# Moving the head-selector rounding step on the scalar engine from the last normalisation stage to the gated-delta input projections

A Trainium2 kernel in raw Bass, reviewed for correctness before it was run.

## The reference

~~~python
import math
import jax
import jax.numpy as jnp
from jax import lax
import numpy as np
D_MODEL = 1024
BATCH = 1
SEQ = 512
DEPTH = 1
DEC_BATCH = 1
DEC_SEQ = 32
PAST_LEN = 256
CHUNK = 64
REC_BLOCK = CHUNK // 4
HG_HEADS = 4
HG_DK = 128
HG_DV = 128
GDN_HEADS = 4
GDN_DK = 128
GDN_DV = 128
CONV_W = 4
D_FF = -(-(8 * D_MODEL) // (3 * 256)) * 256
N_MOD = 6
EPS = 1e-6
HG_QK = HG_HEADS * HG_DK
HG_V = HG_HEADS * HG_DV
GDN_QK = GDN_HEADS * GDN_DK
GDN_V = GDN_HEADS * GDN_DV
CONV_CH = 2 * GDN_QK + GDN_V
IN_SIZES = (HG_QK, HG_QK, HG_V, HG_V, GDN_QK, GDN_QK, GDN_V, GDN_HEADS, GDN_HEADS, GDN_V, D_MODEL, D_MODEL)
D_IN = 2 * HG_QK + 2 * HG_V + 2 * GDN_QK + 2 * GDN_V + 2 * GDN_HEADS + 2 * D_MODEL
kernel_name = "hybrid_hgrn2_gdn_streaming_step"
def rmsnorm(x, w):
    xf = x.astype(jnp.float32)
    y = xf * lax.rsqrt(jnp.mean(jnp.square(xf), axis=-1, keepdims=True) + EPS)
    return (y * w.astype(jnp.float32)).astype(x.dtype)
def l2norm(x):
    xf = x.astype(jnp.float32)
    return xf * lax.rsqrt(jnp.sum(jnp.square(xf), axis=-1, keepdims=True) + EPS)
def split_cols(a, sizes):
    out, start = [], 0
    for s in sizes:
        out.append(a[..., start:start + s])
        start += s
    return out
def to_blocks(a, n_blocks):
    B, T = a.shape[:2]
    pad = [(0, 0), (0, n_blocks * REC_BLOCK - T)] + [(0, 0)] * (a.ndim - 2)
    a = jnp.pad(a, pad).reshape((B, n_blocks, REC_BLOCK) + a.shape[2:])
    return jnp.moveaxis(a, (1, 3), (0, 2))
def from_blocks(o, T):
    n, B, H, L, d = o.shape
    return o.transpose(1, 0, 3, 2, 4).reshape(B, n * L, H, d)[:, :T]
def chunk_gla(q, k, v, log_f, s0):
    T = q.shape[1]
    n = -(-T // REC_BLOCK)
    incl = jnp.tril(jnp.ones((REC_BLOCK, REC_BLOCK), dtype=bool))
    blocks = tuple(to_blocks(a.astype(jnp.float32), n) for a in (q, k, v, log_f))
    def step(S, blk):
        qc, kc, vc, gc = blk
        G = jnp.cumsum(gc, axis=2)
        rel = jnp.exp(jnp.where(incl[:, :, None], G[:, :, :, None, :] - G[:, :, None, :, :], -jnp.inf))
        A = jnp.einsum("bhtd,bhsd,bhtsd->bhts", qc, kc, rel)
        o = jnp.einsum("bhtd,bhdv->bhtv", qc * jnp.exp(G), S) + jnp.einsum("bhts,bhsv->bhtv", A, vc)
        G_last = G[:, :, -1:, :]
        S = jnp.exp(G_last[:, :, 0, :, None]) * S + jnp.einsum("bhsd,bhsv->bhdv", kc * jnp.exp(G_last - G), vc)
        return S, o
    S, o = lax.scan(step, s0.astype(jnp.float32), blocks)
    return from_blocks(o, T), S
def chunk_gated_delta(q, k, v, log_a, beta, s0):
    T = q.shape[1]
    n = -(-T // REC_BLOCK)
    dv = v.shape[-1]
    incl = jnp.tril(jnp.ones((REC_BLOCK, REC_BLOCK), dtype=bool))
    strict = jnp.tril(jnp.ones((REC_BLOCK, REC_BLOCK), dtype=bool), -1)
    eye = jnp.eye(REC_BLOCK, dtype=jnp.float32)
    blocks = tuple(to_blocks(a.astype(jnp.float32), n) for a in (q, k, v, log_a, beta))
    def step(S, blk):
        qc, kc, vc, gc, bc = blk
        G = jnp.cumsum(gc, axis=-1)
        rel = jnp.exp(jnp.where(incl, G[..., :, None] - G[..., None, :], -jnp.inf))
        M = jnp.where(strict, bc[..., :, None] * rel * jnp.einsum("bhtd,bhsd->bhts", kc, kc), 0.0)
        rhs = jnp.concatenate([bc[..., None] * vc, (bc * jnp.exp(G))[..., None] * kc], axis=-1)
        sol = lax.linalg.triangular_solve(eye + M, rhs, left_side=True, lower=True, unit_diagonal=True)
        u = sol[..., :dv] - jnp.einsum("bhtd,bhdv->bhtv", sol[..., dv:], S)
        qk = jnp.einsum("bhtd,bhsd->bhts", qc, kc) * rel
        o = jnp.einsum("bhtd,bhdv->bhtv", qc * jnp.exp(G)[..., None], S) + jnp.einsum("bhts,bhsv->bhtv", qk, u)
        S = jnp.exp(G[..., -1])[..., None, None] * S + jnp.einsum(
            "bhsd,bhsv->bhdv", kc * jnp.exp(G[..., -1:] - G)[..., None], u)
        return S, o
    S, o = lax.scan(step, s0.astype(jnp.float32), blocks)
    return from_blocks(o, T), S
def causal_conv(u, buf, w):
    T = u.shape[1]
    ext = jnp.concatenate([buf.astype(u.dtype), u], axis=1)
    y = ext[:, 0:T] * w[0]
    for j in range(1, CONV_W):
        y = y + ext[:, j:j + T] * w[j]
    return jax.nn.silu(y), ext[:, -(CONV_W - 1):]
def mixer(h, lb, s_hg, s_gdn, s_conv, w_in, hg_norm, conv_w, a_log, dt_bias, gdn_norm, w_pa, w_pb, w_out):
    B, T, _ = h.shape
    proj = h @ w_in
    hq, hf, hi, hog, gq, gk, gv, ga, gb, gz, gate_a, gate_b = split_cols(proj, IN_SIZES)
    heads = lambda a, d: a.reshape(B, T, -1, d)
    hf = hf.astype(jnp.float32)
    lb = lb.astype(jnp.float32)
    log_f = jnp.logaddexp(jnp.log(lb), jnp.log1p(-lb) + jax.nn.log_sigmoid(hf))
    k_hg = (1.0 - lb) * jax.nn.sigmoid(-hf)
    o_hg, s_hg_new = chunk_gla(heads(hq.astype(jnp.float32), HG_DK) * HG_DK ** -0.5, heads(k_hg, HG_DK),
                               heads(hi, HG_DV), heads(log_f, HG_DK), s_hg)
    o_hg = rmsnorm(o_hg, hg_norm) * jax.nn.silu(heads(hog, HG_DV).astype(jnp.float32))
    conv_out, s_conv_new = causal_conv(jnp.concatenate([gq, gk, gv], axis=-1), s_conv, conv_w)
    cq, ck, cv = split_cols(conv_out, (GDN_QK, GDN_QK, GDN_V))
    q = l2norm(heads(cq, GDN_DK)) * GDN_DK ** -0.5
    k = l2norm(heads(ck, GDN_DK))
    v = heads(cv, GDN_DV)
    log_a = -jnp.exp(a_log.astype(jnp.float32)) * jax.nn.softplus(ga.astype(jnp.float32) + dt_bias.astype(jnp.float32))
    beta = jax.nn.sigmoid(gb.astype(jnp.float32))
    o_gdn, s_gdn_new = chunk_gated_delta(q, k, v, log_a, beta, s_gdn)
    o_gdn = rmsnorm(o_gdn, gdn_norm) * jax.nn.silu(heads(gz, GDN_DV).astype(jnp.float32))
    y_a = o_hg.reshape(B, T, HG_V).astype(h.dtype) @ w_pa
    y_b = o_gdn.reshape(B, T, GDN_V).astype(h.dtype) @ w_pb
    y = jax.nn.sigmoid(gate_a) * y_a + jax.nn.sigmoid(gate_b) * y_b
    return y @ w_out, s_hg_new, s_gdn_new, s_conv_new
def swiglu(h, w_up, w_down):
    gate, up = jnp.split(h @ w_up, 2, axis=-1)
    return (jax.nn.silu(gate) * up) @ w_down
def trunk(x, c, s_hg, s_gdn, s_conv, lbs, w_ada, b_ada, norm_mix, w_in, hg_norm, conv_w, gdn_a_log,
          gdn_dt_bias, gdn_norm, w_proj_a, w_proj_b, w_out, norm_ffn, w_up, w_down, final_norm):
    new_hg, new_gdn, new_conv = [], [], []
    for l in range(DEPTH):
        mod = jax.nn.silu(c) @ w_ada[l] + b_ada[l]
        sh1, sc1, g1, sh2, sc2, g2 = [m[:, None, :] for m in jnp.split(mod, N_MOD, axis=-1)]
        h = rmsnorm(x, norm_mix[l]) * (1.0 + sc1) + sh1
        y, hg, gd, cv = mixer(h, lbs[l], s_hg[l], s_gdn[l], s_conv[l], w_in[l], hg_norm[l], conv_w[l],
                              gdn_a_log[l], gdn_dt_bias[l], gdn_norm[l], w_proj_a[l], w_proj_b[l], w_out[l])
        x = x + g1 * y
        h = rmsnorm(x, norm_ffn[l]) * (1.0 + sc2) + sh2
        x = x + g2 * swiglu(h, w_up[l], w_down[l])
        new_hg.append(hg)
        new_gdn.append(gd)
        new_conv.append(cv)
    return rmsnorm(x, final_norm), jnp.stack(new_hg), jnp.stack(new_gdn), jnp.stack(new_conv)
def setup_inputs(seed: int = 0) -> dict:
    key = jax.random.key(seed)
    ks = jax.random.split(key, 24)
    nrm = lambda k, shape, scale: jax.random.normal(k, shape, jnp.float32) * scale
    dt = jnp.exp(jax.random.uniform(ks[15], (DEPTH, GDN_HEADS), jnp.float32, math.log(1e-3), math.log(1e-1)))
    return {
        "x_prompt": nrm(ks[0], (BATCH, SEQ, D_MODEL), 1.0),
        "x_sample": nrm(ks[1], (DEC_BATCH, DEC_SEQ, D_MODEL), 1.0),
        "state_hgrn": nrm(ks[2], (DEPTH, DEC_BATCH, HG_HEADS, HG_DK, HG_DV), 0.5),
        "state_gdn": nrm(ks[3], (DEPTH, DEC_BATCH, GDN_HEADS, GDN_DK, GDN_DV), 0.1),
        "state_conv": nrm(ks[4], (DEPTH, DEC_BATCH, CONV_W - 1, CONV_CH), 1.0),
        "c_prompt": nrm(ks[5], (BATCH, D_MODEL), 1.0),
        "c_sample": nrm(ks[6], (DEC_BATCH, D_MODEL), 1.0),
        "w_ada": nrm(ks[7], (DEPTH, D_MODEL, N_MOD * D_MODEL), 0.5 * D_MODEL ** -0.5),
        "b_ada": nrm(ks[8], (DEPTH, N_MOD * D_MODEL), 0.02),
        "norm_mix": 1.0 + nrm(ks[9], (DEPTH, D_MODEL), 0.02),
        "w_in": nrm(ks[10], (DEPTH, D_MODEL, D_IN), D_MODEL ** -0.5),
        "hg_lb": nrm(ks[11], (DEPTH, HG_QK), 1.0),
        "hg_norm": 1.0 + nrm(ks[12], (DEPTH, HG_DV), 0.02),
        "conv_w": nrm(ks[13], (DEPTH, CONV_W, CONV_CH), CONV_W ** -0.5),
        "gdn_a_log": jnp.log(jax.random.uniform(ks[14], (DEPTH, GDN_HEADS), jnp.float32, 1.0, 16.0)),
        "gdn_dt_bias": dt + jnp.log(-jnp.expm1(-dt)),
        "gdn_norm": 1.0 + nrm(ks[16], (DEPTH, GDN_DV), 0.02),
        "w_proj_a": nrm(ks[17], (DEPTH, HG_V, D_MODEL), HG_V ** -0.5),
        "w_proj_b": nrm(ks[18], (DEPTH, GDN_V, D_MODEL), GDN_V ** -0.5),
        "w_out": nrm(ks[19], (DEPTH, D_MODEL, D_MODEL), D_MODEL ** -0.5),
        "norm_ffn": 1.0 + nrm(ks[20], (DEPTH, D_MODEL), 0.02),
        "w_up": nrm(ks[21], (DEPTH, D_MODEL, 2 * D_FF), D_MODEL ** -0.5),
        "w_down": nrm(ks[22], (DEPTH, D_FF, D_MODEL), D_FF ** -0.5),
        "final_norm": 1.0 + nrm(ks[23], (D_MODEL,), 0.02),
    }
def reference(x_prompt, x_sample, state_hgrn, state_gdn, state_conv, c_prompt, c_sample, w_ada, b_ada,
              norm_mix, w_in, hg_lb, hg_norm, conv_w, gdn_a_log, gdn_dt_bias, gdn_norm, w_proj_a, w_proj_b,
              w_out, norm_ffn, w_up, w_down, final_norm):
    lbs = jnp.cumsum(jax.nn.softmax(hg_lb.astype(jnp.float32), axis=0), axis=0)
    lbs = lbs - lbs[0:1]
    weights = (w_ada, b_ada, norm_mix, w_in, hg_norm, conv_w, gdn_a_log, gdn_dt_bias, gdn_norm,
               w_proj_a, w_proj_b, w_out, norm_ffn, w_up, w_down, final_norm)
    B = x_prompt.shape[0]
    zero_hg = jnp.zeros((DEPTH, B, HG_HEADS, HG_DK, HG_DV), jnp.float32)
    zero_gdn = jnp.zeros((DEPTH, B, GDN_HEADS, GDN_DK, GDN_DV), jnp.float32)
    zero_conv = jnp.zeros((DEPTH, B, CONV_W - 1, CONV_CH), x_prompt.dtype)
    y_prompt, hg_p, gdn_p, conv_p = trunk(x_prompt, c_prompt, zero_hg, zero_gdn, zero_conv, lbs, *weights)
    y_sample, hg_s, gdn_s, conv_s = trunk(x_sample, c_sample, state_hgrn, state_gdn, state_conv, lbs, *weights)
    return (y_prompt, y_sample, hg_p, gdn_p, conv_p, hg_s, gdn_s, conv_s)
_drawn_inputs = setup_inputs
def setup_inputs(seed=0):
    import zlib
    import numpy as np
    out = dict(_drawn_inputs(seed))
    spreads = {}
    factors = {'state_hgrn': 4.965, 'hg_norm': 8.0, 'gdn_norm': 8.0, 'norm_ffn': 8.0, 'final_norm': 2.903}
    for name, (base, spread) in spreads.items():
        noise = np.random.default_rng([zlib.crc32(name.encode()), seed]).standard_normal(out[name].shape)
        drawn = base * np.exp(spread * noise) if base else spread * noise
        out[name] = jnp.asarray(drawn.astype(out[name].dtype))
    for name, factor in factors.items():
        out[name] = (out[name] * factor).astype(out[name].dtype)
    return out
~~~

## The kernel before

This version passed the check below.

Parts that the change does not touch are left out, as marked.

~~~python
from contextlib import ExitStack
import numpy as np
import concourse.bass as bass
from concourse import mybir
F32 = mybir.dt.float32
F32R = mybir.dt.float32r
U32 = mybir.dt.uint32
ALU = mybir.AluOpType
ACT = mybir.ActivationFunctionType
P = 128
D = 1024
KD = D // P
SEQ, DEC = 512, 32
TOK = SEQ + DEC
HALF = TOK // 2
QUARTER = TOK // 4
NH = 4
CONV_W = 4
D_FF = 2816
KF = D_FF // P
QUAD = 32
EPS = 1e-6
RAW = 4
LEVELS = 7
N_CHUNK = SEQ // P
CHUNKS = N_CHUNK + 1
FILLS = [(0, 1), (2, 3), (4,)]
QSCALE = float(P) ** -0.5
EARLY = 4
THIRDS = [range(0, 3), range(3, 6), range(6, KD)]
PACK = 2 * N_CHUNK
LAST_SMALL = 4
STAGES = 4
PLAIN = 4
PART = 10
KP = KD // 2
DOWN_K = (KF - PART) // 2
SUM_BY = {1: "pool", 2: "dve", 4: "dve", 3: "pool"}
SUM_ORDER = (1, 2, 4, 3)
SUM_USED = {1: 2, 2: 3, 4: 4, 3: 5}
READS = (0, 1, 2, 4)
PREPARED = ("g", 1, 2, 4, 3, "d")
FIRST_HI = (1, 2, "g", 4, 3, "d")
FIRST_LO = (1, 2, "g", 4, 3, "d")
T4, B11, NT1, NT2, B22, T3, B21 = range(7)
B12 = 7
NORMED = (B11, B12, B22, B21)
SUMMED = (NT1, NT2, T4)
ROUNDED = (B11, NT1, B22, NT2, T3, B21, T4)
PRODUCTS = (("g", B11), (1, NT1), (2, NT2), (4, B22), (3, T3), ("g", B21), ("d", T4))
SUMS_AT = 3
ADA_TILES = 4 * KD
HK = D // 2
BETWEEN = [
    (('g_x', 0, 0), 1), (('g_y', 0, 2), 1), (('g_y', 0, 4), 4), (('g_y', 0, 6), 2), (('g_u', 0, 0), 3),
    (('g_o', 0, 0), 4), (('g_u', 0, 1), 1), (('split_next', 'hf', (0, 0)), 3), (('g_u', 0, 2), 1), (('g_o', 0, 2), 2),
    (('g_u', 0, 3), 4), (('g_gram', 1, 1), 2), (('g_tok', 1), 2), (('g_x', 1, 0), 4),
    (('split_next', 'hq', (0, 0)), 2), (('g_y', 1, 1), 1), (('g_y', 1, 2), 4), (('split_next', 'hq', (0, 1)), 1),
    (('g_y', 1, 3), 1), (('split_next', 'hf', (1, 0)), 3), (('g_y', 1, 4), 1), (('g_y', 1, 5), 3),
    (('split_next', 'hf', (1, 1)), 1), (('g_y', 1, 6), 2), (('split_next', 'og', 4), 3), (('g_o', 1, 0), 4),
    (('g_u', 1, 1), 2), (('g_o', 1, 1), 1), (('split_next', 'og', 6), 1), (('g_o', 1, 2), 1),
    (('g_u', 1, 3), 3), (('h_diag', 0), 1), (('h_level', 0, 1), 2), (('h_level', 0, 2), 3),
    (('split_next', 'hq', (1, 0)), 2), (('h_level', 0, 6), 4), (('split_next', 'og', 1), 3), (('h_o', 0, 1), 4),
    (('h_o', 0, 2), 1), (('h_o', 0, 3), 1), (('split_next', 'og', 3), 1), (('o_scale', 7), 1),
    (('h_level', 1, 2), 1), (('h_level', 1, 4), 1), (('h_level', 1, 6), 1), (('h_o', 1, 0), 4),
    (('o_scale', 2), 2), (('job', 'gate', ('b', 3)), 1), (('evac', 'pa', 1), 1), (('evac', 'pa', 2), 1),
    (('evac', 'pa', 3), 1), (('job', 'gate', ('a', 5)), 1), (('job', 'gate', ('b', 5)), 2),
    (('split_lo', 'pa', 5), 6), (('evac', 'pb', 5), 1), (('job', 'gate', ('a', 6)), 1),
    (('job', 'gate', ('b', 6)), 1), (('split_lo', 'pa', 6), 4), (('job', 'gate', ('a', 7)), 1),
    (('job', 'gate', ('b', 7)), 1), (('split_lo', 'pa', 7), 5), (('evac', 'pb', 7), 1),
]
O_ORDER = [4, 5, 6, 7, 0, 1, 2, 3]
COL = dict(hq=0, hf=512, hi=1024, hog=1536, gq=2048, gk=2560, gv=3072, gagb=3584, gz=3592,
           gate_a=4104, gate_b=5128)
EXT = CONV_W - 1 + SEQ + CONV_W - 1 + DEC
ROW = TOK + 8
CO = EXT - (CONV_W - 1)
SMP = SEQ + CONV_W - 1
VA = dict(b_ada=0, conv_w=48)
VB = dict(norm_mix=0, norm_ffn=8, final=16, hg=24, gdn=25, c=26, conv_state=42)
NA, NB = 96, 78
def length(c):
    return P if c < N_CHUNK else DEC
class Job:
    def __init__(self, w, nk, src, k0, group, first, last, m=P, cols=None):
        self.w, self.nk, self.src, self.k0, self.group = w, nk, src, k0, group
        self.first, self.last, self.m, self.cols = first, last, m, cols or m
def make_plan(t):
    jobs, groups, plan, quicks = [], [], [], []
    def tile(w, c0, m=P):
        return w[:, c0:c0 + m].rearrange("(k p) m -> p k m", p=P)
    def add(kind, arg, parts):
        g = len(groups)
        for n, part in enumerate(parts):
            plan.append(("job", len(jobs)))
            plan.append(("half", len(jobs)))
            jobs.append(Job(group=g, first=(n == 0), last=(n == len(parts) - 1), **part))
        groups.append((kind, arg, len(jobs) - 1))
        plan.append(("evac", g))
    def proj(kind, arg, c0):
        add(kind, arg, [dict(w=tile(t["w_in"], c0), nk=KD, src="h", k0=0)])
    def do(name, *arg):
        plan.append((name, *arg))
    def gdn_inputs(pair):
        return [lambda name=name, slot=slot, h=h:
                proj("conv", (name, pair, h, slot + h), COL[name] + (2 * pair + h) * P)
                for name, slot in (("gk", 2), ("gq", 0), ("gv", 4)) for h in range(2)]
    def hg_inputs(name, pair):
        return [lambda h=h: proj(name, (pair, h), COL[name] + (2 * pair + h) * P) for h in range(2)]
    def parts_of(*work, fine=False):
        mark = len(plan)
        for w in work:
            w()
        parts, head = [], []
        for s in plan[mark:]:
            if s[0] in ("job", "half"):
                job = jobs[s[1]]
                if fine:
                    for q, ks in enumerate(THIRDS):
                        parts.append([3.0 * len(ks) / KD, head + [s if q == 0 else ("more", s[1], int(s[0] == "half"), q)]])
                        if q == 0 and s[0] == "half":
                            parts[-1][1].append(("split_next", s[1]))
                        head = []
                    continue
                parts.append([3.0 * job.nk / KD, head + [s]])
                head = []
            else:
                parts[-1][1].append(s)
        del plan[mark:]
        return parts
    def braid(a, b):
        out, j = [], 0
        for i, x in enumerate(a):
            out.append(x)
            while j < len(b) and (j + 1) * len(a) <= (i + 1) * len(b):
                out.append(b[j])
                j += 1
        return out + b[j:]
    NEED = dict(g_gram=1.6, g_tok=2.8, g_row=2.4, g_x=1.0, g_y=1.2, g_w=1.0, g_u=1.0, g_o=1.3, h_diag=2.2, h_level=2.5, h_k=2.0,
                h_o=1.3, g_norm=0.6, onorm=0.4)
    def need(step):
        name = step[0]
        if step in (("g_u", 0, N_CHUNK), ("g_bcast", 1)):
            return (0.0, 2.0)[name == "g_bcast"] * NEED["g_u"]
        if name in ("g_u", "g_o", "h_o") and step[2] in (0, N_CHUNK):
            return (0.0, 2.0)[step[2] == N_CHUNK] * NEED[name]
        return NEED.get(name, 0.0)
    def weave(steps, parts):
        whole, cost = sum(need(x) for x in steps), sum(p[0] for p in parts)
        wanted = given = 0.0
        left = list(parts)
        for x in steps:
            plan.append(x)
            wanted += need(x) * cost / whole
            while left and given + left[0][0] / 2 <= wanted:
                c, out = left.pop(0)
                given += c
                plan.extend(out)
        for c, out in left:
            plan.extend(out)
    def duo(*adds):
        mark = len(plan)
        for one in adds:
            one()
        steps = plan[mark:]
        del plan[mark:]
        plan.append(("duo", *[s[1] for s in steps if s[0] == "job"]))
        plan.extend(s for s in steps if s[0] not in ("job", "half"))
    for c in range(3):
        do("x_sq", c)
    do("x_first", 0)
    do("x_sq", 3)
    do("x_first", 1)
    do("x_sq", 4)
    do("vectors")
    do("x_first", 2)
    do("c_cols")
    do("x_first", 3)
    do("x_first", 4)
    GK0, GK1, GQ0, GQ1 = range(4)
    do("split", GK0)
    do("ada_rows", 0)
    do("ada_T", 0)
    do("h1", 0)
    do("ada_rows", 1)
    do("gab", 0)
    do("part", GK0, (0,))
    do("ada_T", 1)
    do("part", GK0, (1,))
    do("split", GK1)
    do("h1", 1)
    do("part", GK1, (0, 1))
    do("gab", 1)
    do("part", GK0, (2, 3))
    do("ada_rows", 2)
    do("part", GK1, (2,))
    do("ada_T", 2)
    do("part", GK1, (3,))
    do("h1", 2)
    do("ada_rows", 3)
    do("gab", 2)
    do("part", GK0, (4,))
    do("ada_T", 3)
    do("part", GK0, (5,))
    do("part", GK1, (4, 5))
    do("h1", 3)
    do("sel")
    do("gab", 3)
    do("part", GK0, (6, 7))
    do("split_hi", GQ0)
    do("part", GK1, (6, 7))
    def gdn_steps(pair, extra):
        s = [("g_gram", pair, 0), ("g_gram", pair, 1), ("g_tok", pair), ("g_row", pair)]
        for lv in range(LEVELS):
            s.append(("g_x", pair, lv))
            if lv:
                s.append(("g_y", pair, lv))
        s.append(("g_w", pair))
        tail = []
        for cs in ((0, 4), (1,), (2,), (3,)):
            spread = [("g_bcast", 1)] if pair == 0 and N_CHUNK in cs else []
            tail += [[("g_u", pair, c) for c in cs] + spread, [("g_o", pair, c) for c in cs]]
        return s + [x for both in braid(tail, extra) for x in both] + [("g_end", pair)]
    def hg_steps(pair):
        s = ([("conv_out",)] if pair == 0 else []) + [("h_diag", pair)]
        s += [("h_level", pair, lv) for lv in range(LEVELS)]
        s.append(("h_k", pair))
        s += [("h_o", pair, c) for c in (0, 4, 1, 2, 3)]
        s.append(("h_end", pair))
        return s
    def norm_steps(heads):
        return [(name, n) for n in heads for name in ("o_sq", "onorm")]
    def around(work, inside, after):
        first, *rest = parts_of(work)
        plan.extend(first[1])
        for x in inside:
            do(*x)
        for p in rest:
            plan.extend(p[1])
        for x in after:
            do(*x)
    gk0, gk1, gq0, gq1, gv0, gv1 = gdn_inputs(0)
    mark = len(plan)
    gk0()
    gk1()
    del plan[mark:]
    do("evac", 0)
    do("split_lo", GQ0)
    do("gab_sum")
    around(gq0, [("split_hi", GQ1), ("taps", 0, 0), ("taps", 0, 1), ("gab_rows",), ("split_lo", GQ1), ("evac", 1),
                 ("g_sp",), ("taps", 1, 0), ("taps", 1, 1), ("g_a",)], [])
    around(gq1, [("g_scan",), ("g_sq", 0, 2), ("g_sq", 0, 3), ("g_norm", 0, 2)], [("g_rows",), ("c_load",)])
    around(gv0, [("g_sq", 0, 0), ("g_norm", 0, 3)], [("g_bcast", 0)])
    around(gv1, [("g_sq", 0, 1), ("g_norm", 0, 0), ("g_rel", 0)], [])
    gk0, gk1, gq0, gq1, gv0, gv1 = gdn_inputs(1)
    around(gk0, [("g_norm", 0, 1)], [])
    ahead = [[("g_sq", 1, 2)], [("g_sq", 1, 3)], [("g_norm", 1, 2)], [("g_sq", 1, 0)], [("g_norm", 1, 3)], [],
             [("g_sq", 1, 1)], [("g_norm", 1, 0)], [("g_rel", 1)], [("g_norm", 1, 1)]]
    weave(gdn_steps(0, ahead), parts_of(gk1, gq0, gq1, gv0, gv1, *hg_inputs("hf", 0), fine=True))
    def og(n):
        return lambda: proj("og", n, COL["hog" if n < NH else "gz"] + n % NH * P)
    def hg_rest(pair):
        def second():
            mark = len(plan)
            hq0()
            plan.insert(mark + 1, ("h_v", pair))
        hq0, hq1 = hg_inputs("hq", pair)
        return [*hg_inputs("hi", pair), second, hq1]
    weave(gdn_steps(1, []),
          parts_of(*hg_rest(0), *hg_inputs("hf", 1), *[og(n) for n in range(NH, 2 * NH)], fine=True))
    weave(braid(hg_steps(0), norm_steps(range(NH, 2 * NH))),
          parts_of(*hg_rest(1), *[og(n) for n in range(NH)], fine=True))
    def gate(k, m):
        return lambda: proj("gate", (k, m), COL["gate_" + k] + m * P)
    weave(braid(hg_steps(1), norm_steps(range(2))),
          parts_of(*[gate(k, m) for m in range(EARLY - 1) for k in "ab"], fine=True))
    around(gate("a", EARLY - 1), norm_steps([2])[:1] + norm_steps([3])[:1], norm_steps([2])[1:] + norm_steps([3])[1:])
    for k, m, inside, after in (("b", EARLY - 1, O_ORDER[0:1], O_ORDER[1:3]), ("a", EARLY, O_ORDER[3:4], O_ORDER[4:6]),
                                ("b", EARLY, O_ORDER[6:7], O_ORDER[7:8])):
        around(gate(k, m), [("ogate", n) for n in inside], [])
        if m < EARLY:
            evac = plan.pop()
            plan.extend([("split_hi", len(jobs) + 1), evac, ("split_lo", len(jobs) + 1)])
        for n in after:
            do("ogate", n)
    for m in range(KD):
        if m > EARLY:
            gate("a", m)()
            gate("b", m)()
        at = max(n for n, x in enumerate(plan) if x[0] == "evac")
        plan.insert(at, ("split_hi", len(jobs) + 1))
        do("split_lo", len(jobs) + 1)
        add("pb", m, [dict(w=tile(t["w_pb"], m * P), nk=NH, src="o", k0=NH)])
        add("pa", m, [dict(w=tile(t["w_pa"], m * P), nk=NH, src="o", k0=0)])
        if m == EARLY - 1:
            do("x_load")
    do("gain2")
    for m in range(KD):
        add("out", m, [dict(w=tile(t["w_out"], m * P), nk=KD, src="y", k0=0)])
    plan.insert(len(plan) - 1, ("split", len(jobs) + 1))
    def up(m):
        add("ffg", m, [dict(w=tile(t["w_up"], m * P), nk=KD, src="h2", k0=0)])
        add("ffu", m, [dict(w=tile(t["w_up"], D_FF + m * P), nk=KD, src="h2", k0=0)])
        do("up_mul", m)
    def quick(m):
        u = len(quicks)
        quicks.append((len(jobs), m))
        for c0 in (0, D_FF):
            jobs.append(Job(tile(t["w_up"], c0 + m * P), KD, "x7", 0, None, True, True))
        return u
    def prepare(u):
        return [("q_add", u, 1), ("q_hi", u, 1), ("q_add", u, 2), ("q_lo", u, 1), ("q_hi", u, 2), ("q_add", u, 4)], \
               [("q_hi", u, "g"), ("q_lo", u, 2), ("q_lo", u, "g"), ("q_hi", u, 4), ("q_add", u, 3)], \
               [("q_lo", u, 4), ("q_hi", u, 3), ("q_lo", u, 3), ("q_hi", u, "d"), ("q_lo", u, "d")]
    def quick_run(ms, rest):
        us = [quick(m) for m in ms]
        for u in us:
            nxt = u + 1 if u < us[-1] else None
            for p in range(len(PRODUCTS)):
                do("q_mul", u, p)
            if u == us[1]:
                do("q_read", u, 0)
            if u > us[0]:
                do("q_a", u - 1, 0)
                do("q_hi", u, "d")
                do("q_ahi", u - 1)
                do("q_lo", u, "d")
                do("q_alo", u - 1)
            if u != us[1]:
                do("q_read", u, 0)
            if u == us[0]:
                do("q_read", u, 1)
                plan.extend(rest)
            if nxt is None:
                do("split", len(jobs))
            else:
                do("q_hi", nxt, "g")
                do("q_lo", nxt, "g")
                do("q_add", nxt, 1)
            if u > us[0]:
                do("q_read", u, 1)
            if u == us[1]:
                do("q_read", u, 2)
            if nxt is not None:
                do("q_hi", nxt, 1)
            if u != us[1]:
                do("q_read", u, 2)
            if nxt is not None:
                do("q_add", nxt, 2)
                do("q_lo", nxt, 1)
                do("q_hi", nxt, 2)
            do("q_c12", u)
            if u == us[0]:
                do("q_read", u, 3)
            do("q_silu", u, 1)
            if nxt is not None:
                do("q_add", nxt, 4)
                do("q_hi", nxt, 4)
                do("q_lo", nxt, 2)
            if u > us[0]:
                do("q_read", u, 3)
            do("q_c22", u)
            do("q_a", u, 1)
            if nxt is not None:
                do("q_lo", nxt, 4)
                do("q_add", nxt, 3)
            do("q_c11", u)
            if nxt is not None:
                do("q_hi", nxt, 3)
                do("q_lo", nxt, 3)
            do("q_silu", u, 0)
        do("q_a", us[-1], 0)
        do("q_ahi", us[-1])
        do("q_alo", us[-1])
    def behind_step(step, *steps):
        at = plan.index(step) + 1
        plan[at:at] = steps
    u0 = len(jobs)
    for n in range(2):
        do("first_chunks", u0 + n)
    do("split", u0 + 2)
    do("sums")
    for b in NORMED:
        do("x_norm", b)
    for b in (B11, B12, B22):
        do("x_shift", b)
    mark = len(plan)
    duo(lambda: up(0))
    for m in range(1, PLAIN):
        up(m)
    evac = [s for s in plan[mark:] if s[0] == "evac"]
    rest = {n: [] for n in range(len(evac))}
    sums, high, low = prepare(0)
    rest[0] = [("x_hi", B11)]
    rest[1] = [("x_sum", NT2), ("x_lo", B11), ("up_mul", 0)]
    rest[2] = [("x_hi", NT1), ("x_shift", B21), ("x_sum", T3), ("x_lo", NT1), ("x_hi", B22)]
    rest[3] = [("up_mul", 1), ("x_hi", NT2), ("x_sum", T4), ("x_lo", B22), ("x_hi", T3)]
    rest[4] = [("x_hi", B21), ("x_lo", NT2), ("x_lo", T3), ("x_hi", T4)]
    rest[5] = [sums[0], ("up_mul", 2), sums[1], ("x_lo", B21), *sums[2:]]
    rest[6] = [*high, ("x_lo", T4), low[0]]
    del plan[mark:]
    plan.append(("duo", u0, u0 + 1))
    for n, one in enumerate(evac):
        i = u0 + n + 2
        if n >= 2:
            plan.extend([("job", u0 + n), ("half", u0 + n)])
        if n == 0:
            plan.extend([("split_hi", i + 1), one, ("x_sum", NT1), *rest[n]])
            continue
        ahead = n > 1 and n + 2 < len(evac)
        if ahead:
            plan.append(("split_hi", i))
        plan.append(one)
        if n + 2 < len(evac):
            plan.append(("split_lo", i))
        plan.extend(rest[n])
    quick_run(range(PLAIN, PART), [("up_mul", PLAIN - 1), *low[1:]])
    for m in range(KD):
        add("down_a", m, [dict(w=t["w_down"][k0 * P:(k0 + nk) * P, m * P:(m + 1) * P].rearrange("(k p) m -> p k m", p=P),
                               nk=nk, src="a", k0=k0) for k0, nk in ((0, PART // 2), (PART // 2, PART // 2))])
    sums, high, low = prepare(len(quicks))
    behind_step(("half", len(jobs) - 2), *sums)
    behind_step(("half", len(jobs) - 1), *high)
    plan.append(low[0])
    quick_run(range(PART, KF), low[1:])
    for m in range(KD):
        mark = len(plan)
        add("down", m, [dict(w=t["w_down"][k0 * P:(k0 + nk) * P, m * P:(m + 1) * P].rearrange("(k p) m -> p k m", p=P),
                             nk=nk, src="a", k0=k0) for k0, nk in ([(PART, DOWN_K), (PART + DOWN_K, DOWN_K)] if m < KD - 1 else
                                                [(PART, KD), (PART + KD, KF - PART - KD)])])
        if m < KD - 1:
            if m:
                plan.insert(mark + 3, ("y_t", m - 1))
            continue
        steps = plan[mark:]
        del plan[mark:]
        plan.extend(s for s in steps if s[0] == "job")
        plan.insert(mark + 1, ("y_t", m - 1))
        do("last", 0)
        first, *rest = [s for s in steps if s[0] == "half"]
        plan.append(first)
        do("tail", 0)
        plan.extend(rest)
    do("last", 1)
    do("tail", 1)
    cut = {s[1] for s in plan if s[0] == "more"}
    def behind(at, steps, stops):
        while plan[at][0] not in stops:
            x = plan[at]
            if x[0] == "evac" and "conv" in stops and groups[x[1]][0] == "conv":
                break
            at += 1
# ... lines 453 to 455 left out
    for g, x in enumerate(groups):
        if x[0] == "conv" and g > 1:
            at = plan.index(("evac", g)) + 1
            if x[2] in cut:
                stops = ("conv", "g_sq", "g_tok", "g_gram", "h_diag")
                at = behind(at, ("g_y", "g_u", "g_o"), stops)
                plan.insert(at, ("taps", g, 0))
# ... lines 463 to 468 left out
    for n in range(len(plan) - 1, -1, -1):
        if plan[n][0] in ("g_norm", "onorm"):
            stops = ("g_norm", "onorm", "g_rel", "g_gram", "ogate", "h_diag", "duo")
            woven = any(x[0] == "more" for x in plan[n - 12:n])
            at = behind(n + 1, ("g_u", "g_o", "h_level", "h_o"), stops) if woven else n + 1
            plan.insert(at, ("g_scale" if plan[n][0] == "g_norm" else "o_scale", *plan[n][1:]))
    def key(step):
        name = step[0]
# ... lines 477 to 495 left out
def bank_users(step):
    name, a = step[0], step[1:]
    n = len(FILLS)
    return {
        "vectors": ["dve"] * 2, "x_first": ["act", "dve"] if name == "x_first" and a[0] < N_CHUNK else ["act"], "sums": ["act"] * 2, "onorm": ["act"] * 2,
        "ada_rows": ["act"], "ada_T": ["dve", None, None] if name == "ada_T" and a[0] < STAGES - 1 else ["dve"],
        "gab": ["act"] if name == "gab" and a[0] == STAGES - 1 else [], "gab_sum": ["act"] * 2, "g_rows": ["dve"], "g_norm": ["act"] * 2, "g_bcast": ["act"] * n, "g_gram": ["dve"] * n,
        "g_tok": ["act"] * n + ["dve"] * n, "g_row": ["dve"] * n,
        "g_x": ["dve" if name == "g_x" and a[1] == 0 else "act"],
# ... lines 505 to 510 left out
GROUP_USER = dict(conv="act", hi="act", hq="act", hf="act", og="act",
                  gate="act", pa="dve", pb="dve", out="dve", ffg="dve", ffu="dve", down="dve", down_a="dve")
def build(nc, t, outs):
# ... lines 514 to 547 left out
    assert all(s[1] == i for i, s in enumerate(s for s in plan if s[0] == "evac"))
    sq_no = {n: sum(x[0] in ("g_sq", "o_sq") for x in plan[:n]) for n in range(len(plan))}
    ctx = ExitStack()
    with ctx:
        def sb(name, shape, dt=F32):
            return ctx.enter_context(nc.sbuf_tensor(name, shape, dt))
        def sem(name):
            return ctx.enter_context(nc.semaphore(name))
# ... lines 556 to 575 left out
        rn = sb("rn", [P, 2, TOK])
        sel = nc.alloc_sbuf_tensor_at("sel", [NH, NH, P], F32, offset=rn_at)
        sq_at = (nc.sbuf_base + 31) // 32 * 32
        sq = sb("sq", [P, 2, TOK])
# ... lines 580 to 609 left out
        S = at("rec", "S", [P, 3, 2, P])
        relT = at("rec", "relT", [P, CHUNKS, 2, P])
        N = at("rec", "N", [P, CHUNKS, 2, P], off=base + 0 * tile)
        PT = at("rec", "PT", [P, CHUNKS, 2, P], off=base + 1 * tile)
# ... lines 614 to 717 left out
        G = ctx.enter_context(nc.psum_tensor("G", [P, 2, 2, 512], F32))
        R = ctx.enter_context(nc.psum_tensor("R", [P, 4, 512], F32))
# ... lines 720 to 801 left out
        def fill_view(bank, cs, square=True):
            L = length(cs[0])
# ... lines 804 to 806 left out
        def feat_view(bank, cs):
            L = length(cs[0])
            return R[:, bank, 0:len(cs) * 2 * L].rearrange("p (c h t) -> p c h t", c=len(cs), h=2)
        def heads_view(slots, cs):
            L = length(cs[0])
# ... lines 812 to 829 left out
        PIECES = [(0, 0, slice(0, HALF), slice(0, HALF)),
                  (0, 1, slice(0, SEQ - HALF), slice(HALF, SEQ)),
                  (1, 1, slice(SEQ - HALF, HALF), slice(SEQ, TOK))]
        GROUPS = [slice(0, SEQ), slice(SEQ, TOK)]
        norms = {}
        for n, s in enumerate(plan):
            norms[n] = sum(dict(sums=1, onorm=1, g_norm=1).get(x[0], 0) for x in plan[:n])
        Y_ORDER = [("dve", 2), ("act", 3), ("dve", N_CHUNK), ("dve", 0), ("act", 1)]
        SPLIT = 2 * P
        Y_CUT = 3 * P
        TAIL = [range(2, CHUNKS), range(0, 2)]
        LAST = [(slice(SPLIT, TOK), [slice(SPLIT, SEQ), slice(SEQ, TOK)]), (slice(0, SPLIT), [slice(0, SPLIT)])]
        head_norms = {n: sum(dict(onorm=1, g_norm=1).get(x[0], 0) for x in plan[:n]) for n in range(len(plan))}
        last_bank = {n: first_fill[n] + len(bank_users(s)) - 1 for n, s in enumerate(plan)}
        def spot(*step):
            return plan.index(step)
        def joined(x, cs):
            L = length(cs[0])
# ... lines 848 to 867 left out
        for n, x in enumerate(plan):
            if x[0] in ("g_sq", "o_sq"):
                assert head_norms[n] >= sq_no[n] - 1, x
        def unit(name, pair):
# ... lines 872 to 906 left out
        def _(sp):
# ... lines 908 to 928 left out
            sp.dma_start(gab_sel[:, :, :], t["gate_select"]).then_inc(const_in, 16)
            sp.dma_start(sel[:, :, :], t["head_select"]).then_inc(const_in, 16)
            sp.dma_start(masks_c[:, :, :], t["level_masks_c"]).then_inc(const_in, 16)
            sp.wait_ge(fill_done, last_bank[spot("x_first", N_CHUNK)] + 1)
# ... lines 933 to 957 left out
        def _(pool):
# ... lines 959 to 973 left out
            for n, step in enumerate(plan):
                name = step[0]
                if name == "c_load":
                    pool.wait_ge(fill_done, last_bank[n - 1] + 1)
                    pool.wait_ge(row_lo, 2)
# ... lines 979 to 1040 left out
        def _(act):
# ... lines 1042 to 1096 left out
            def chunk_pieces(dst, square, feat=False):
                out = []
                for cs in FILLS:
                    L = length(cs[0])
# ... lines 1101 to 1108 left out
            for n, step in enumerate(plan):
# ... lines 1110 to 1189 left out
                elif name == "c_cols":
# ... lines 1191 to 1194 left out
                    act.activation(c_cols[:, :, 0:2], vT[:, NA + VB["c"]:NA + VB["c"] + 2 * KD]
                                   .rearrange("p (g k) -> p k g", g=2), ACT.Silu).then_inc(c_sig, 1)
                elif name in ("sums", "onorm", "g_norm"):
                    rnorm(n, dict(sums=D, onorm=P, g_norm=1)[name])
                elif name == "c_silu":
                    act.wait_ge(c_in, 64)
                    loaded[0] = "silu"
                    act.activation(c_first[:, :, :], c_first[:, :, :], ACT.Silu).then_inc(c_part_ready, 1)
                    act.activation(c_part[:, :, :], c_part[:, :, :], ACT.Silu).then_inc(c_part_ready, 1)
                elif name == "sel":
                    act.wait_ge(pad_zero, 2)
                    act.wait_ge(ones_set, 1)
                    act.wait_ge(const_in, 48)
                    act.activation(sel_r[0:NH, :, :], sel[:, :, :], ACT.Copy)
                    act.activation(sel_r[QUAD:QUAD + NH, :, :], sel[:, :, :], ACT.Copy).then_inc(sel_ready, 1)
                elif name == "ada_rows":
                    read_banks(n, 0, [(ada_rows[:, a[0] % 2, :], lambda b: R[:, b, 0:P])])
# ... lines 1212 to 1235 left out
                elif name == "g_a":
# ... lines 1237 to 1241 left out
                    act.activation(row_parts[0:NH, 0, :], rows[:, 0, :], ACT.Copy).then_inc(row_hi, 1)
                elif name == "g_rows":
                    act.wait_ge(pg_ready, 1)
                    act.activation(row_parts[0:NH, 1, :], rows[:, 3, :], ACT.Copy).then_inc(row_hi, 1)
                elif name == "g_sq":
                    if seen["conv"] in (conv_no[a] + 1, 12):
                        conv_silu()
# ... lines 1249 to 1406 left out
        def _(dve):
# ... lines 1408 to 1473 left out
            for n, step in enumerate(plan):
# ... lines 1475 to 1645 left out
                elif name == "taps":
# ... lines 1647 to 1659 left out
                    dve.scalar_tensor_tensor(cy[:, :], ext[:, 3:3 + CO], w[3], cy[:, :], ALU.mult, ALU.add).then_inc(cy_ready, 1)
                elif name == "g_scan":
                    dve.wait_ge(a_ready, 1)
                    for c in range(CHUNKS):
# ... lines 1664 to 1667 left out
                    dve.tensor_tensor(row_parts[QUAD:QUAD + NH, 0, :], rows[:, 0, :], row_parts[0:NH, 0, :].bitcast(F32),
                                      ALU.subtract).then_inc(row_lo, 1)
                elif name == "g_rows":
                    dve.wait_ge(row_hi, 2)
                    dve.tensor_tensor(row_parts[QUAD:QUAD + NH, 1, :], rows[:, 3, :], row_parts[0:NH, 1, :].bitcast(F32),
# ... lines 1673 to 1687 left out
                    link(ins)
                elif name == "g_sq":
                    pair, k = a
                    dve.wait_ge(conv_ready, conv_no[pair, k] + 1)
# ... lines 1692 to 1695 left out
                elif name == "g_scale":
                    pair, k = a
                    x = inp[:, pair, k, :]
                    r_ = rnorm(spot("g_norm", *a))
                    dve.scalar_tensor_tensor(x, x, QSCALE if k < 2 else 1.0, r_, ALU.mult, ALU.mult)\
                        .then_inc(rn_used, 1)
                elif name == "g_rel":
                    pair = a[0]
                    wait_bank(dve, last_bank[spot("g_bcast", pair)])
                    for c in range(CHUNKS):
                        L = length(c)
# ... lines 1707 to 1710 left out
                elif name == "g_gram":
                    pair = a[0]
                    for k, cs in enumerate(FILLS if a[1] == 0 else []):
                        b = bank(n, k)
                        L = length(cs[0])
# ... lines 1716 to 1722 left out
                    for k, cs in enumerate(FILLS if a[1] == 1 else []):
                        b = bank(n, k)
                        L = length(cs[0])
# ... lines 1726 to 1768 left out
                elif name == "g_u":
                    pair, c = a
                    L = length(c)
# ... lines 1772 to 1866 left out
                elif name == "tail":
                    dve.wait_ge(tok_rn, a[0] + 1)
                    wait_bank(dve, last_bank[spot("y_t", KD - 2)])
                    for c in TAIL[a[0]][::2]:
                        L = length(c)
# ... lines 1872 to 1947 left out
        def _(pe):
# ... lines 1949 to 1999 left out
            for n, step in enumerate(plan):
# ... lines 2001 to 2122 left out
                elif name == "tail":
# ... lines 2124 to 2134 left out
                    if turn == 0:
                        fill(n, 2, [tr(lambda b: R[0:DEC, b, 0:P], y[:, SEQ:TOK])])
                elif name in ("g_norm", "onorm"):
                    pe.wait_ge(sq_ready, head_norms[n] + 1)
                    j = head_norms[n] % 2
                    if name == "onorm":
                        sums_of_parts(n, sq_hi[:, j, :], sq_lo[:, j, :])
                    else:
                        sums_of(n, 0, sq[:, j, :])
                elif name == "g_rows":
                    pe.wait_ge(pg_ready, 1)
                    fill(n, 0, [tr(lambda b, c=c, j=j: R[0:length(c), b, c * 8 + 4 * j:c * 8 + 4 * j + 4],
# ... lines 2147 to 2155 left out
                elif name == "g_gram":
                    pair = a[0]
                    pe.wait_ge(rn_used, max(norms[spot("g_norm", pair, k)] for k in ((2, 3), (0, 1, 2, 3))[a[1]]) + 1)
                    q, k_ = inp[:, pair, 0:2, :], inp[:, pair, 2:4, :]
                    y = (k_, q)[a[1]]
# ... lines 2161 to 2222 left out
                elif name == "g_u":
                    pair, c = a
                    L = length(c)
# ... lines 2226 to 2241 left out
                elif name in ("g_o", "h_o"):
                    pair, c = a
                    L = length(c)
# ... lines 2245 to 2304 left out
_INS = ["x_prompt", "x_sample", "state_hgrn", "state_gdn", "c_prompt", "c_sample", "w_in",
        "hg_lb", "w_proj_a", "w_proj_b", "w_out", "w_up", "w_down"]
_IN_VECTORS = ["b_ada", "conv_w", "norm_mix", "norm_ffn", "final_norm", "hg_norm", "gdn_norm", "c_prompt", "c_sample",
               "state_conv", "gdn_dt_bias", "gdn_a_log"]
_OUTS = [(1, SEQ, D), (1, DEC, D), (1, 1, NH, P, P), (1, 1, NH, P, P), (1, 1, CONV_W - 1, 12 * P),
         (1, 1, NH, P, P), (1, 1, NH, P, P), (1, 1, CONV_W - 1, 12 * P)]
def constants():
# ... lines 2312 to 2318 left out
    small = np.tile(small, (P // QUAD, 1, 1)).astype(np.float32)
# ... lines 2320 to 2325 left out
    low = np.tile(low, (P // QUAD, 1, 1)).astype(np.float32)
# ... lines 2327 to 2342 left out
def kernel(**inputs):
# ... lines 2344 to 2349 left out
    for name, value in [*((n, inputs[n]) for n in _INS), *constants().items(), ("x_t", x_t), ("vectors_a", vectors_a),
# ... lines 2351 to 2355 left out
        t[name] = nc.dram_tensor(f"in_{name}", a.shape, mybir.dt.from_np(a.dtype), kind="ExternalInput").ap()
# ... lines 2357 to 2359 left out
    outs = [nc.dram_tensor(f"out_{i}", shape, F32, kind="ExternalOutput").ap() for i, shape in enumerate(_OUTS)]
# ... lines 2361 to 2364 left out
~~~

## The change

The `sel` step rounds the head-select matrix into `sel_r`, which the gated-delta broadcasts use as a matmul operand. It does not need to run as early as the last `h1` stage, where the scalar engine is on the path to the first projections. The change takes it out of that stage and runs it just after the second query projection starts, ahead of `g_scan`. That is still before the norms that reuse its source memory and before the first `g_bcast`.

~~~diff
--- before.py
+++ after.py
@@ -203,9 +203,8 @@
     do("ada_T", 3)
     do("part", GK0, (5,))
     do("part", GK1, (4, 5))
     do("h1", 3)
-    do("sel")
     do("gab", 3)
     do("part", GK0, (6, 7))
     do("split_hi", GQ0)
     do("part", GK1, (6, 7))
@@ -248,9 +247,9 @@
     do("split_lo", GQ0)
     do("gab_sum")
     around(gq0, [("split_hi", GQ1), ("taps", 0, 0), ("taps", 0, 1), ("gab_rows",), ("split_lo", GQ1), ("evac", 1),
                  ("g_sp",), ("taps", 1, 0), ("taps", 1, 1), ("g_a",)], [])
-    around(gq1, [("g_scan",), ("g_sq", 0, 2), ("g_sq", 0, 3), ("g_norm", 0, 2)], [("g_rows",), ("c_load",)])
+    around(gq1, [("sel",), ("g_scan",), ("g_sq", 0, 2), ("g_sq", 0, 3), ("g_norm", 0, 2)], [("g_rows",), ("c_load",)])
     around(gv0, [("g_sq", 0, 0), ("g_norm", 0, 3)], [("g_bcast", 0)])
     around(gv1, [("g_sq", 0, 1), ("g_norm", 0, 0), ("g_rel", 0)], [])
     gk0, gk1, gq0, gq1, gv0, gv1 = gdn_inputs(1)
     around(gk0, [("g_norm", 0, 1)], [])
~~~

## The check

The check is the build for the chip, then a run in the instruction-level simulator with its race detector on. The run must end, and the outputs must be finite and agree with the reference within bounds. The ways it can end:

A. it passes
B. a data race: two accesses to the same memory (SBUF, PSUM or DRAM) that nothing orders, a PSUM bank conflict among them
C. a semaphore race: a wait that different increments can meet, or an increment or clear that is not ordered with a wait and can change what the wait sees
D. deadlock or hang: instructions wait on each other for ever, whether the build finds the cycle, the simulator stops, or the run times out
E. NaN or inf turns up in an output or on the way
F. wrong values: finite, but they differ from the reference by more than the check allows
G. a read of memory that was never written or still holds another tile's data, or an access out of bounds
H. the build refuses the kernel: no space, an operand or instruction that the hardware rules do not allow, or a check of the builder such as low-precision accumulation
I. the chip stops the program with an error

## The review, before the run

Only one step moves. `sel` goes from before `("gab", 3)` to just after the first `job` part of gq1, ahead of `("g_scan",)`. It owns two ACT copies and no visible PSUM bank.

**Source memory.** `sel` is placed at `offset=rn_at`, under `rn`.
- It takes 4 × 128 × 4 = 2048 bytes per partition, inside the 2176 bytes of `rn` slot 0. The source must therefore be read before the first norm writes `rn`.
- That norm is `("g_norm", 0, 2)`, later in the same `inside` list.
- `bank_users` gives `g_norm` to ACT, so the read and the overwrite are in program order on one engine, read first.
- The visible code shows no other early use of `rn`. An overlay in the left-out allocations cannot be excluded.

**Arrival of the source.** `act.wait_ge(const_in, 48)` equals three DMAs at 16 each (`gab_sel`, `sel`, `masks_c`). SP issues all three before its wait on `x_first`, so this wait is satisfied early and cannot stall at the new place.

**Consumer of `sel_r`.** The matrix pairs with `row_parts` (rows 0:4 and 32:36) and serves the row broadcast. The first broadcast is `("g_bcast", 0)`, after gv0 and after the new `sel`. `sel_ready` still gets one increment, on the second of two in-order copies. A hang would need PE to wait for `sel_ready` ahead of the new `sel`, for example in `gab_sum`. `gab_sum` uses `gab_sel` and has no evident need for the head selector.

**Deadlock.** ACT now runs `g_a` before `sel`. `g_a` feeds DVE's `g_scan` through `a_ready`, and `row_hi` releases the subtraction. Nothing in that exchange needs `sel`, and the copies wait only on start-up work. No cycle appears.

**Plan bookkeeping.**
- The step moves inside the plan without changing the order of evacs, jobs, norms or squares.
- `c_load` uses `last_bank[n - 1]`, and its predecessor is still `g_rows`.
- The 12-step look-back for `"more"` sees none in this region, with or without the extra step.
- The `head_norms[n] >= sq_no[n] - 1` assertion counts only norms and squares, so it is unchanged.

**Numerics and tables.** The same two `ACT.Copy` instructions produce the same values. Cheap functions such as copy are in every table set, per the Trainium skill's "ScalarE: Activation LUTs", so no table state changes.

**Least trusted place: waits that later steps may inherit.** `sel` also held `act.wait_ge(pad_zero, 2)` and `act.wait_ge(ones_set, 1)`.
- The count of 2 suggests two zero fills, probably `sel_r` and `row_parts`, both using rows 0:4 and 32:36 with a gap between.
- A fill of `row_parts` that starts at partition 0 overlaps `act.activation(row_parts[0:NH, 0, :], rows[:, 0, :], ACT.Copy)` in `g_a`.
- Before the change, ACT passed the `pad_zero` wait ahead of `g_a`. Now `g_a` runs in the gq0 group, ahead of `sel`.
- If the left-out lines of `g_a` have no wait of their own, and no other chain joins the filling engine to ACT, the fill and the copy are an unordered write pair.
- - Chains that would close it: a fill by DVE followed by DVE work whose result ACT waits for; or a fill by Pool followed by Pool compute whose result ACT waits for.
- `ones_set` is less of a worry. The visible need for ones and norm constants starts at `g_norm`, still after `sel`. A `g_sp` bias taken from a ones tile would be exposed in the same way.

In time, the fills should be finished long before `g_a`, so wrong values are unlikely. If this place is faulty, the race detector would be what reports it. The source, consumer and counts close on visible lines. The inherited wait does not, but several likely chains cover it.

Chances: A 58%, B 25%, C 2%, D 6%, E 1%, F 2%, G 2%, H 3%, I 1%.

Forecast: A.

## The result

The version failed with a data race.

~~~text
RaceCondition: Single-core race (core 0)
WRITE(rn) without proper synchronization with prior op READ(sel_49) which is Activation instruction #84, but this WRITE is only synchronized with Activation instructions through #82.
Prior Instruction I-1033 : ACT Activation out=[dt.float32r@sel_r_set+16384:[[512, 4], [1, 512]]] in=[dt.float32@sel_49_set:[[512, 4], [1, 512]], 0, 1, 0] func=ActivationFunctionType.Copy  update:S[sel_ready]++1
Current Instruction I-1036 : ACT Activation wait:S[fill_done]>=29 out=[dt.float32@rn_set:[[1088, 128], [1, 512]]] in=[dt.float32@R_set:[[2048, 128], [1, 512]], dt.float32@eps_set:[[1, 128], [1, 1]], 1, 0] func=ActivationFunctionType.Ln  update:S[bank_read_act]++1
~~~

## The repair

A later version passed the same check. Against the failing version:

~~~diff
--- before.py
+++ after.py
@@ -241,20 +241,20 @@
     gk0, gk1, gq0, gq1, gv0, gv1 = gdn_inputs(0)
     mark = len(plan)
     gk0()
     gk1()
     del plan[mark:]
     do("evac", 0)
     do("split_lo", GQ0)
     do("gab_sum")
     around(gq0, [("split_hi", GQ1), ("taps", 0, 0), ("taps", 0, 1), ("gab_rows",), ("split_lo", GQ1), ("evac", 1),
-                 ("g_sp",), ("taps", 1, 0), ("taps", 1, 1), ("g_a",)], [])
-    around(gq1, [("sel",), ("g_scan",), ("g_sq", 0, 2), ("g_sq", 0, 3), ("g_norm", 0, 2)], [("g_rows",), ("c_load",)])
+                 ("sel",), ("g_sp",), ("taps", 1, 0), ("taps", 1, 1), ("g_a",)], [])
+    around(gq1, [("g_scan",), ("g_sq", 0, 2), ("g_sq", 0, 3), ("g_norm", 0, 2)], [("g_rows",), ("c_load",)])
     around(gv0, [("g_sq", 0, 0), ("g_norm", 0, 3)], [("g_bcast", 0)])
     around(gv1, [("g_sq", 0, 1), ("g_norm", 0, 0), ("g_rel", 0)], [])
     gk0, gk1, gq0, gq1, gv0, gv1 = gdn_inputs(1)
     around(gk0, [("g_norm", 0, 1)], [])
     ahead = [[("g_sq", 1, 2)], [("g_sq", 1, 3)], [("g_norm", 1, 2)], [("g_sq", 1, 0)], [("g_norm", 1, 3)], [],
              [("g_sq", 1, 1)], [("g_norm", 1, 0)], [("g_rel", 1)], [("g_norm", 1, 1)]]
     weave(gdn_steps(0, ahead), parts_of(gk1, gq0, gq1, gv0, gv1, *hg_inputs("hf", 0), fine=True))
     def og(n):
         return lambda: proj("og", n, COL["hog" if n < NH else "gz"] + n % NH * P)
~~~

## Why

**The fault.** In the failing version `("sel",)` stands in the gq1 group, ahead of `("g_scan",)`, and the first norm `("g_norm", 0, 2)` is in the same list. `sel` is allocated over `rn`: `sel = nc.alloc_sbuf_tensor_at("sel", [NH, NH, P], F32, offset=rn_at)`. The norm's first write therefore overwrites the source of the `sel` copies.

**The two accesses.** The prior instruction writes `sel_r_set+16384`. A row of `sel_r` is 512 elements, and 32 × 512 = 16384, so the output starts at partition `QUAD`. This is the second copy of the step, `act.activation(sel_r[QUAD:QUAD + NH, :, :], sel[:, :, :], ACT.Copy).then_inc(sel_ready, 1)`. It reads 512 floats on 4 partitions. The current instruction is the norm's `Ln`, which writes the first 512 columns of `rn` on 128 partitions (row step 1088 = 2 × 544). The 2048 bytes per partition of `sel` lie exactly under that write.

**Why program order did not help.** Both instructions are on ACT, the read first. The detector does not accept that alone. By the message, the waits up to the `Ln`, its own `S[fill_done]>=29` included, prove ACT instructions through #82 and no later one. The second copy is #84, and #83 is presumably the first.

`fill_done` comes from PE. PE's visible wait in this step is `pe.wait_ge(sq_ready, head_norms[n] + 1)`, and `g_sq` on DVE waits for `conv_ready`. The message shows that nothing PE had learnt by then came from an ACT instruction later than #82. The copies' only signal is `sel_ready`, and nothing on the way to the `Ln` waits for it.

**Why the earlier place passed.** There `sel` preceded `g_sp` and `g_a` on ACT. `g_a` ends with an instruction that signals `row_hi`, and DVE's `g_scan` waits for `a_ready` before DVE's `g_sq`. Those squares feed PE, and PE's fill feeds the `Ln`. A wait that proves a later ACT instruction also proves the earlier `sel` copies, as the wording "through #82" implies.

**The repair.** The two changed lines are one move: `("sel",)` leaves the gq1 list and goes after `("evac", 1)`, before `("g_sp",)`. Both copies again precede `g_a` on ACT, so the path ACT, DVE, PE, ACT covers them. No wait is added. The move cures the ordering, because the existing semaphores then prove the read finished before the overwrite. It does not silence the check.

Another way would keep the failing position and have ACT wait for `sel_ready` to reach 1 before the first norm's write (not run).

**Not settled.** The increment of `a_ready` and most of `g_a` are left out, so which semaphore carries the order in the two passing versions is inferred. Which instruction is #82 is not shown. The review's suspicion about the `pad_zero` wait was not reported. The failing run names only this one pair, and the repair puts `sel`, with its waits, ahead of `g_a` again.

## On a chip

Harm on a chip is not shown: this is a write after a read on one engine, and the ScalarE queue is strict FIFO, so the copy starts reading before the `Ln` starts writing. The skill pages give no measurement of a write after a read between two ScalarE instructions, so they do not prove this order safe. If the write did overtake the read, `sel_r` would hold norm values and the broadcasts would be wrong.

## The review in hindsight

The review found the right pair, `sel` under `rn` and `g_norm` overwriting it, and then closed it with this step: "so the read and the overwrite are in program order on one engine, read first." It assumed without checking that program order on one engine counts as ordering.

Raw kernels often need a wait even on one engine, and the Trainium skill's "VectorE: DVE Perf Modes" gives measured stale reads between consecutive instructions of one engine. The question to ask was which semaphore proves the copies complete before the `Ln`.

The printed lines give the material. The second copy signals only `sel_ready`. PE's norm fill waits for `sq_ready`, and DVE's `g_sq` waits for `conv_ready`. The signals of `g_a`, which came after `sel` at its old place, now come before it on ACT. That leaves the moved copies with no visible waiter ahead of the `Ln`.

The review did ask what later steps inherit from the moved step, but only about its waits, `pad_zero` and `ones_set`. It did not ask whether the moved step itself had relied on the signals that used to follow it. The 25% for B rested on another pair, the fill of `row_parts`. The overlap arithmetic and the check of the `const_in` wait stand up.

## What to carry to other kernels

When a step moves later in a hand-synchronised kernel, check which later signals of its own engine used to prove it complete, and whether they still come after it. For a buffer laid over another, name the semaphore path from the last read to the first overwrite, even when both are on one engine. In this run the detector went by what waits prove and did not accept program order on one engine, so an increment nobody on that path waits for adds no order to it.
